# A change to a kernel

A Trainium2 kernel in raw Bass. Each change is traced through the code before it is run; then its result is given, and at the end why.

## The inputs

From the reference program:

~~~python
D_MODEL = 1024
BATCH = 1
SEQ = 256
DEPTH = 2
PLE_DIM = 256
HEAD_DIM = 128
MIX_WIDTH = D_MODEL
N_HEADS_A = MIX_WIDTH // (2 * HEAD_DIM)
A_QK_DIM = HEAD_DIM // 2
A_V_DIM = HEAD_DIM
N_HEADS_B = MIX_WIDTH // (2 * HEAD_DIM)
N_HEADS_C = MIX_WIDTH // HEAD_DIM
ROPE_THETA = 500000.0
ROPE_FRACTION = 4
QBLK = 128
DILATED_PATTERNS = ((128, 1), (512, 4), (2048, 16))
FORGET_BIAS_INIT = 2.0
RMS_EPS = 1e-6
N_EVEN = (DEPTH + 1) // 2
N_ODD = DEPTH // 2
A_QK_WIDTH = N_HEADS_A * 2 * A_QK_DIM
A_V_WIDTH = N_HEADS_A * A_V_DIM
B_WIDTH = N_HEADS_B * HEAD_DIM
EVEN_IN = 2 * A_QK_WIDTH + A_V_WIDTH + 3 * B_WIDTH + N_HEADS_B + MIX_WIDTH
ODD_IN = 4 * MIX_WIDTH
GRID_W = 64
CTX_LEN = 256
HEAD_DIM_2 = 64
A_HEADS = (D_MODEL // HEAD_DIM_2) // 2
A_KV_HEADS = 2
A_WIDTH = A_HEADS * HEAD_DIM_2
B_HEADS = (D_MODEL // HEAD_DIM_2) // 2
B_WIDTH_2 = B_HEADS * HEAD_DIM_2
DECAY_LORA = 64
ICLR_LORA = 64
GATE_LORA = 128
C_HEADS = D_MODEL // HEAD_DIM_2
C_KV_HEADS = 4
def setup_inputs(seed=0):
    out = dict(first_inputs(seed))
    for name, value in second_inputs(seed + 1).items():
        if name != "x":
            out[name + "_2"] = value
    return out
def setup_inputs(seed=0):
    import zlib
    import numpy as np
    out = dict(_drawn_inputs(seed))
    spreads = {}
    factors = {'norm_g': 4.308,
     'b_forget': 64.0,
     'qn_a': 8.0,
     'kn_a': 8.0,
     'qn_b': 8.0,
     'kn_b': 8.0,
     'lam_q1': 8.0,
     'lam_q2': 2.767,
     'subln_g': 8.0,
     'qn_c': 8.0,
     'kn_c': 8.0,
     'b_mod_2': 11.476,
     'q_gain_2': 64.0,
     'k_gain_2': 64.0,
     'rwkv_w2_2': 5.659,
     'rwkv_a0_2': 3.381,
     'rwkv_a2_2': 2.744,
     'rwkv_k_k_2': 64.0,
     'rwkv_k_a_2': 59.576,
     'rwkv_gn_w_2': 64.0,
     'rwkv_gn_b_2': 64.0,
     'sink_2': 177.449,
     'ctx_2': 5.187,
     'c_ctx_2': 5.608,
     'ffn_in_2': 4.73,
     'ffn_out_2': 4.756,
     'rwkv_r_k_2': 8.0,
     'odd_w_in_2': 8.0,
     'odd_w_out_2': 8.0}
    for name, (base, spread) in spreads.items():
        noise = np.random.default_rng([zlib.crc32(name.encode()), seed]).standard_normal(out[name].shape)
        drawn = base * np.exp(spread * noise) if base else spread * noise
        out[name] = __import__('jax').numpy.asarray(drawn.astype(out[name].dtype))
    for name, factor in factors.items():
        out[name] = (out[name] * factor).astype(out[name].dtype)
    return out
~~~

## The kernel

This version passes the check below. Parts that the changes do not touch are left out, as marked.

~~~python
from contextlib import ExitStack
import numpy as np
import concourse.bass as bass
from concourse import mybir
ALU = mybir.AluOpType
ACT = mybir.ActivationFunctionType
F32 = mybir.dt.float32
F32R = mybir.dt.float32r
I32 = mybir.dt.int32
AX_X = mybir.AxisListType.X
P = 128
D = 1024
# ... lines 13 to 16 left out
COLS = 256
TILE = KC * COLS
RING = 3
BANKS = 8
SPLITS = 2
LAST_SPLITS = 5
EARLY = 3
# ... lines 24 to 41 left out
LEVELS = 6
# ... lines 43 to 51 left out
def const_tables():
# ... lines 53 to 76 left out
    count = (dist >= 0) * ((dist <= 128) * 1 + (dist % 4 == 0) + (dist % 16 == 0))
# ... lines 78 to 92 left out
        later, earlier = (b, a) if direction == 0 else (a, b)
        for lvl in range(LEVELS):
# ... lines 95 to 307 left out
def ffn_halves(order, n):
    halves = []
    for at, (name, which, j) in enumerate(order):
# ... lines 311 to 313 left out
        elif name == "ffn_out" and which == n:
            part, j = j
# ... lines 316 to 343 left out
    def next(self):
        self.n += 1
        return (self.n - 1) % BANKS, (self.n - 1) // BANKS
# ... lines 347 to 350 left out
        before = self.seen.get(name, 0)
        self.seen[name] = before + more
        return before
def build(nc, ins, out):
    order = weight_order()
    with ExitStack() as ctx:
        def sb(name, shape, dt=F32, stack=ctx):
            return stack.enter_context(nc.sbuf_tensor(name, shape, dt))
        sems = {}
        def sem(name):
            if name not in sems:
                sems[name] = ctx.enter_context(nc.semaphore(name))
            return sems[name]
        psum = [ctx.enter_context(nc.psum_tensor(f"bank{b}", [P, 512], F32)) for b in range(BANKS)]
        bank_full = [sem(f"bank_full{b}") for b in range(BANKS)]
        bank_free = [sem(f"bank_free{b}") for b in range(BANKS)]
# ... lines 367 to 548 left out
        for way in scan:
# ... lines 550 to 804 left out
        def _(pe):
# ... lines 806 to 813 left out
            def take_bank():
                b, use = turns.next()
                if use:
                    pe.wait_ge(bank_free[b], use)
                return psum[b], bank_full[b]
            done_tiles, last_product = [0], [0]
            def take_tile():
                n = tile_no[0]
                tile_no[0] += 1
                if done_tiles[0]:
                    b, use = last_product[0] % BANKS, last_product[0] // BANKS
                    pe.wait_ge(bank_full[b], use + 1)
# ... lines 826 to 853 left out
            def sum_squares(c, parts, counted=None):
# ... lines 855 to 863 left out
                for t, cols in enumerate(parts):
# ... lines 865 to 892 left out
            def project(name, layer, tok):
                b_w = tally("w_split", KC)
                for c, h in enumerate(window_halves):
# ... lines 896 to 901 left out
                    if c == 3:
                        sum_squares(0, [slice(0, tok)])
                    for kc in range(KC):
                        if c == KC - 1 and kc == KC - 2:
                            sum_squares(ADDED, [slice(0, tok)])
                            sum_squares(KC - 2, [slice(0, tok)])
                        hi, lo = (part[:, kc, :] for part in window_out)
# ... lines 909 to 916 left out
                sum_squares(KC - 1, [slice(0, tok)])
# ... lines 918 to 989 left out
            def rates(w, hf, ms):
                taken = [take_bank() for d in range(2)]
                pe.wait_ge(sem("lora_ready"), 1)
                for k, m in enumerate(ms):
                    for d, (bank, full) in enumerate(taken):
# ... lines 995 to 999 left out
            def blend(layer):
# ... lines 1001 to 1009 left out
                def k_and_values():
# ... lines 1011 to 1029 left out
                    for half, cols in enumerate(token_parts(TOK, True)):
# ... lines 1031 to 1069 left out
                def values():
# ... lines 1071 to 1074 left out
                    for half, (bank, full) in enumerate(taken):
# ... lines 1076 to 1086 left out
                for what, i in blend_order(layer):
# ... lines 1088 to 1102 left out
                    elif what == "pair":
                        if 2 * i < len(units):
                            pe.wait_ge(sem("heads_roped"), b_r + blend_needs(layer, 2 * i))
                        if i == PAIR_LAG + 1:
                            b, use = held["v"]
                            pe.wait_ge(bank_free[b], use + 1)
# ... lines 1109 to 1122 left out
            def attention(us):
                n = len(us)
                b_p, b_t = tally("p_ready", n), tally("pT_ready", n)
                def step(i):
                    if i < n:
# ... lines 1128 to 1130 left out
                        for lhs, rhs, width, more in u.scores:
# ... lines 1132 to 1134 left out
                            for k, (l2, r2) in enumerate(more):
# ... lines 1136 to 1146 left out
                    if i >= 3:
# ... lines 1148 to 1150 left out
                        for k, (p0, dv, pv) in enumerate(u.outs):
                            for a, (kt, v) in enumerate(pv):
# ... lines 1153 to 1157 left out
            def attention_pairs(us):
# ... lines 1159 to 1161 left out
                def step(i):
                    if i < n:
# ... lines 1164 to 1166 left out
                        for k, (_, _, width, _) in enumerate(two[0].scores):
# ... lines 1168 to 1173 left out
                    if i >= lag + 1:
# ... lines 1175 to 1177 left out
                        for b, use in copied[j]:
                            pe.wait_ge(bank_free[b], use + 1)
                        for k in range(len(two[0].outs)):
                            last = len(two[0].outs[k][2]) - 1
                            for a in range(last + 1):
                                for e, u in enumerate(two):
# ... lines 1184 to 1221 left out
            def mixer(layer):
# ... lines 1223 to 1249 left out
                def first_values():
# ... lines 1251 to 1253 left out
                    for kc in range(KC):
                        pe.wait_ge(sem("x_gained"), KC * layer + kc + 1)
                        for m, (bank, full) in enumerate(banks):
# ... lines 1257 to 1281 left out
                for what, i in mixer_order(layer):
# ... lines 1283 to 1292 left out
                    elif what == "unit":
                        if i < len(units):
                            name, count = unit_needs(layer, i)
                            pe.wait_ge(sem(name), done[name] + count)
                            if layer == 0 and i == 8:
                                pe.wait_ge(sem("cum_ready"), 1)
                        if i == 3:
                            b, use = taken["v"]
                            pe.wait_ge(bank_free[b], use + 1)
# ... lines 1302 to 1329 left out
            def ffn(layer, which, tok):
# ... lines 1331 to 1336 left out
                begun = 2 if last_ffn else EARLY
# ... lines 1338 to 1366 left out
                for t, cols in enumerate(parts_of_tokens):
                    late = lags if t == 0 else (0, 0, 0)
                    for at in range(KC + max(late)):
# ... lines 1370 to 1373 left out
                        for n in range(begun):
# ... lines 1375 to 1378 left out
                for n, h in enumerate(halves):
                    if n < begun or (ends and h.kind == "out" and h.c >= KC - 2):
# ... lines 1381 to 1461 left out
            def recurrence():
# ... lines 1463 to 1474 left out
                def read(what, hf, g):
                    n, pick = 2 * (1 - hf) + g, (slice(None), slice(2 * g, 2 * g + 2), half_cols[hf])
# ... lines 1477 to 1482 left out
                        pe.matmul(two(bank[:, :]), blk, homes[0]["rt"][hf][:, 2 * g:2 * g + 2, :], start=True, stop=True).then_inc(full, 1)
                    else:
                        for k in range(2):
                            m = 2 * g + k
                            mm = pe.matmul(bank[:, k * SEQ:(k + 1) * SEQ], s2("g2")[:, m * P:(m + 1) * P],
                                           ph3["lora"][:, 2, half_cols[hf]], start=True, stop=True)
                        mm.then_inc(full, 1)
                def small(product, h, c):
                    bank, lhs, rhs, swapped, part = product
                    r, col = by_head(c), by_head(h)
                    return pe.matmul(part(bank[by_head(c ^ swapped), col]), lhs[r, col], part(rhs[r, col]), start=True, stop=True)
                def product_of(kind, i, d, lvl, bank):
                    way, mt = scan[d], scan[d]["mt"][i % 2]
                    if kind == "inner":
                        return bank, way["b"], way["m"], d, lambda t: t
                    if kind == "inverse":
# ... lines 1499 to 1506 stand in the diff
                    if what == "tokens":
                        for d in range(2):
                            pe.wait_ge(sem(f"decayed{d}"), 1 + i // 2)
                            for name in ("lw", "bt"):
                                bank, full = take_bank()
                                for m in range(4):
                                    mm = pe.transpose(bank[:, m * P:(m + 1) * P], at_pair(d, name, pairs[d])[:, m, :], ident)
                                mm.then_inc(full, 1)
                        return
                    if what == "inner":
                        lvl, d = more
                        beside = beside_inner(lvl, d)
                        if beside:
                            kind, e, at_lvl = beside
                            bank, full = take_bank()
                            wait_for_outer(i, e, at_lvl)
                            second, second_full = product_of(kind, i, e, at_lvl, bank), full
                        bank, full = take_bank()
# ... lines 1525 to 1530 stand in the diff
                                    mm.then_inc(full, 1)
                                if beside:
                                    mm = small(second, h, c)
                                    if (h, c) == (7, 1):
                                        mm.then_inc(second_full, 1)
                        return
                    if what == "outer":
                        lvl, d = more
                        bank, full = take_bank()
# ... lines 1540 to 1545 stand in the diff
                        return
                    if what == "products":
                        k, nth = more
                        if k == 0:
                            near, pair, far = (take_bank() for _ in range(3))
                            for g in range(4):
                                for c in range(2):
                                    rows = [by_head(nth ^ d) for d in range(2)]
                                    bt, kt = ([at_pair(d, name, pairs[d])[rows[d], g, by_head(c)] for d in range(2)] for name in ("bt", "kt"))
                                    here, there, left, right = by_head(c), by_head(1 - c), by_head(g), by_head(4 + g)
                                    groups = ((near, here, left, bt[0], kt[0]), (pair, here, left, bt[1], kt[1]),
                                              (near, here, right, kt[0], bt[0]), (pair, there, right, bt[1], kt[1]),
                                              (far, there, left, kt[1], bt[1]))
                                    for (bank, full), to, at, lhs, rhs in groups:
                                        mm = pe.matmul(bank[to, at], lhs, rhs, start=True, stop=True)
                                        if (g, c) == (3, 1) and not (to is here and at is left):
                                            mm.then_inc(full, 1)
                            return
                        taken = [take_bank() for d in range(2)]
                        for n in range((2, 2, 1)[k]):
                            for g in range(4):
                                for c in range(2):
                                    for d in range(2):
                                        bt, kt, lw, rt = (at_pair(d, name, pairs[d]) for name in ("bt", "kt", "lw", "rt"))
                                        lhs, rhs = (((lw, kt), (lw, rt)), ((bt, rt),))[k - 1][n]
                                        rows = by_head(nth ^ d)
# ... lines 1572 to 1584 left out
                    for d in range(2):
# ... lines 1586 to 1589 left out
                        elif what == "u":
                            pe.wait_ge(sem(f"chunk_x{d}"), n + 1)
                            pe.wait_ge(sem(f"mt_ready{d}"), LEVELS * (i + 1))
# ... lines 1593 to 1681 left out
        def _(act):
# ... lines 1683 to 1689 left out
            def full_bank():
                b, use = turns.next()
                act.wait_ge(bank_full[b], use + 1)
                return psum[b], bank_free[b]
            def wait_read(free):
                act.wait_ge(free, (turns.n - 1) // BANKS + 1)
            def start():
# ... lines 1697 to 1700 left out
                bank, free = full_bank()
# ... lines 1702 to 1710 left out
            def project(name, layer, tok):
                window_weight(2)
                window_weight(3)
                for c in range(KC):
                    if 4 <= c + 3 < KC:
                        window_weight(c + 3)
                    if c == 4:
                        take_sums([slice(0, tok)])
                    square(c, [slice(0, tok)], turns.next())
            out_used, gated = [0], {}
            def out_high(kc, tok):
                nc.scalar.activation(ph2["x_hi"][:, kc, 0:tok], ph2["o"][:, kc, 0:tok], ACT.Copy).then_inc(sem("o_hi_ready"), 1)
# ... lines 1723 to 1730 left out
            def project_parts(tok):
                act.dma_start(c_silu[:], ins["c"]).then_inc(sem("c_in"), 16)
                for kc in range(OUT_FIRST, KC):
                    b, use = gated[0, (kc - OUT_FIRST) // 2]
                    act.wait_ge(bank_free[b], use + 1)
# ... lines 1736 to 1756 left out
            def rates(w, hf, ms):
                other_table()
                to, bias = (sig, "w0") if w == "w2" else (rate, "a0")
                for d in range(2):
                    bank, free = full_bank()
                    for k, m in enumerate(ms):
# ... lines 1763 to 1779 left out
            def blend(layer):
# ... lines 1781 to 1783 left out
                def dense(n):
                    h = halves[n]
                    if h.kind == "shift":
                        bank, _ = full_bank()
                        shifted[h.c] = (turns.n - 1) % BANKS, (turns.n - 1) // BANKS
                        act.wait_ge(sem("keep_ready"), 1)
                        nc.scalar.activation(rec_chunks[h.c], bank[:, :], ACT.Copy, scale=keep[:, h.c:h.c + 1]).then_inc(sem("kept"), 1)
                        return
                    bank, free = full_bank()
                    if layer:
                        nc.scalar.activation(ph4["q"][:, h.c, :], bank[:, :], ACT.Copy,
# ... lines 1795 to 1797 left out
                    else:
                        nc.scalar.activation(ph2[h.kind][:, h.c, :], bank[:, :], ACT.Copy).then_inc(free, 1)
                        wait_read(free)
                def values():
                    for half in range(2 if layer else 1):
                        bank, free = full_bank()
                        v = ph4["v"][:, 2 * half:2 * half + 2, :] if layer else ph2["v"][:, :, :]
                        nc.scalar.activation(v.rearrange("p t c -> p (t c)"), bank[:, :], ACT.Copy).then_inc(free, 1)
                def scaled_k(m):
                    b, use = shifted[4 + m]
                    act.wait_ge(bank_free[b], use + 1)
                    link(nc.scalar.activation(kk[:, m, :], ph3["k"][:, m, :], ACT.Copy, scale=param("k_k", m)))
                def lora():
                    b, use = shifted[14]
                    act.wait_ge(bank_free[b], use + 1)
# ... lines 1813 to 1860 left out
            def root_of_sums(t, cols):
                b, use = sums[t]
                r = rstd[:, cols]
                act.wait_ge(bank_full[b], use + 1)
                nc.scalar.activation(r, psum[b][:, 0:cols.stop - cols.start], ACT.Ln, scale=1.0 / D,
# ... lines 1866 to 1875 left out
            def square_part(c, t, came=None):
                if came is not None:
                    b, use = came
                    act.wait_ge(bank_free[b], use + 1)
# ... lines 1880 to 1894 left out
            def square(c, parts, came):
# ... lines 1896 to 1898 left out
                begun, tok = 0, parts[-1].stop
                if c == KC - 1:
                    added[0] += ADDED
                    if len(parts) > 1:
# ... lines 1903 to 1905 left out
                        begun = SEQ
                act.wait_ge(bank_free[b], use + 1)
                nc.scalar.activation(squares[c][:, begun:tok], x[:, c, begun:tok], ACT.Square).then_inc(sem("squares"), 1)
            added = [0]
            def split_high(halves, n, used, place=split_half, private=EARLY, slots=SPLITS):
# ... lines 1911 to 1914 left out
                nc.scalar.activation(place(n)[0][:, 0:h.nk, :], raw_half(h), ACT.Copy).then_inc(sem("w_hi_ready"), 1)
            def split_high_last(halves, n, used):
# ... lines 1917 to 1920 left out
                nc.scalar.activation(last_half(n)[0][:, 0:h.nk // 2], raw_last(h), ACT.Copy).then_inc(sem("w_hi_ready"), 1)
            def norm_stage(kind, which, tok, summed):
                exp_and_ln()
                if not summed:
# ... lines 1925 to 1927 left out
                    take_sums([slice(0, tok)])
                    act.wait_ge(sem("params_in"), 16)
                by_token = token_parts(tok, parted_norm(kind, tok))
                begun = EARLY
                if kind == "split" and tok == TOK:
                    begun = early_splits(which)
                    if begun == 0:
                        split_high(halves_of[0], 0, 0)
                        begun = 1
                for t, cols in enumerate(by_token):
# ... lines 1938 to 1944 left out
                if kind in ("split", "mixed"):
# ... lines 1946 to 1949 left out
                    for n in range(KC * len(by_token)):
                        kc, part = n % KC, by_token[n // KC]
                        act.wait_ge(sem("x_scaled"), b + n + 1)
                        for k in range(part.start // SEQ, part.stop // SEQ):
                            cols = slice(k * SEQ, (k + 1) * SEQ)
# ... lines 1955 to 1958 left out
                        nc.scalar.activation(x_hi[:, kc, part], scaled[:, kc, part], ACT.Copy).then_inc(sem("x_hi_ready"), 1)
# ... lines 1960 to 1963 left out
                        if begun < EARLY and n in (0, 2):
# ... lines 1965 to 1967 left out
            def heads_of_blend(steps):
                held = {}
                def step(what, i):
# ... lines 1971 to 1977 left out
                    elif what == "root":
                        b, use = held[i]
                        r, half_square = rs2[:, i % 2, :], ms2[:, i % 2, :]
                        act.wait_ge(bank_full[b], use + 1)
                        link(nc.scalar.activation(r, psum[b][:, :], ACT.Ln, scale=1.0 / st.dim, bias=param("eps")))
# ... lines 1983 to 1986 left out
            def head_norms(steps, ready=None):
                def step(what, i):
                    if not steps[i].gain:
                        return
                    if what == "square":
                        if ready is not None:
                            b, use = ready(i)
                            act.wait_ge(bank_free[b], use + 1)
# ... lines 1995 to 2000 left out
            def attention(us):
# ... lines 2002 to 2004 left out
                def step(i):
                    if i < n:
                        b, use = turns.next()
                    if 2 <= i < n + 2:
                        u = us[i - 2]
                        bank, free = full_bank()
                        nc.scalar.activation(u.bufs["pT"][:, (i - 2) % 2, 0:u.width], bank[:, 0:u.width], ACT.Copy).then_inc(sem("pT_ready"), 1)
                        act.wait_ge(sem("pT_ready"), b_t + i - 1)
                        act.nop().then_inc(free, 1)
                    if i < n:
# ... lines 2015 to 2017 left out
                        for k in range(u.parts):
                            last = nc.scalar.activation(u.bufs["p"][:, i % 3, k * w:(k + 1) * w], psum[b][:, k * w:(k + 1) * w], ACT.Exp,
                                                        bias=stats[:, i % 4, k:k + 1],
                                                        accum_out=stats[:, i % 4, 2 + k:3 + k])
                        last.then_inc(bank_free[b], 1)
                        act.wait_ge(bank_free[b], use + 1)
                        act.nop().then_inc(sem("exp_ready"), 1)
                    if i >= 3:
                        u = us[i - 3]
                        bank, free = full_bank()
# ... lines 2028 to 2030 left out
                        nc.scalar.activation(u.dst, bank[p0:p0 + dv, 0:k * P].rearrange("p (k t) -> p k t", k=k),
                                             ACT.Copy).then_inc(free, 1)
                return step, came_out
            def attention_pairs(us):
# ... lines 2035 to 2037 left out
                def step(i):
                    taken = [turns.next() for _ in range(2)] if i < n else []
                    if i >= lag + 1:
                        u = us[2 * (i - lag - 1)]
                        bank, free = full_bank()
# ... lines 2043 to 2046 left out
                        nc.scalar.activation(dst, src, ACT.Copy).then_inc(done, 1)
                    if lag <= i < n + lag:
                        for e in range(2):
                            u = us[2 * (i - lag) + e]
                            bank, free = full_bank()
                            nc.scalar.activation(u.bufs["pT"][:, e, 0:u.keys], bank[:, 0:u.keys], ACT.Copy).then_inc(free, 1)
                    for e, (b, _) in enumerate(taken):
# ... lines 2054 to 2056 left out
                        for k in range(u.parts):
                            last = nc.scalar.activation(u.bufs["p"][:, (2 * i + e) % slots, k * w:(k + 1) * w],
                                                        psum[b][:, k * w:(k + 1) * w], ACT.Exp, bias=stats[:, at, k:k + 1],
                                                        accum_out=stats[:, at, 2 + k:3 + k])
                        last.then_inc(bank_free[b], 1)
# ... lines 2062 to 2065 left out
            def mixer(layer):
# ... lines 2067 to 2076 left out
                def value_out(h):
                    _, _, m, c = halves[h]
                    b, use = evicted[h]
                    act.wait_ge(bank_full[b], use + 1)
                    nc.scalar.activation(ph1["v"][:, m, c * COLS:(c + 1) * COLS], psum[b][:, 0:COLS], ACT.Copy,
                                         scale=token_root[:, m:m + 1]).then_inc(bank_free[b], 1)
                def dense(h):
# ... lines 2084 to 2086 left out
                    if kind == "v":
                        evicted[h] = turns.next()
                        waiting.append(h)
                        if h == ROOTS_AFTER:
                            bank, free = full_bank()
                            nc.scalar.activation(token_root, bank[:, 0:2], ACT.Copy).then_inc(free, 1)
# ... lines 2093 to 2098 left out
                    bank, free = full_bank()
                    evicted[h] = (turns.n - 1) % BANKS, (turns.n - 1) // BANKS
                    if kind == "heads":
                        nc.scalar.activation(ph1["q"][:, c, :], bank[:, 0:SEQ], ACT.Copy).then_inc(free, 1)
                    elif h <= SILU_AFTER[layer]:
                        nc.scalar.activation(ph1["z"][:, c, :], bank[:, 0:SEQ], ACT.Copy).then_inc(free, 1)
# ... lines 2105 to 2113 left out
                def forget():
                    exp_and_ln()
                    bank, free = full_bank()
# ... lines 2117 to 2121 left out
                def silu():
                    other_table()
                    b, use = evicted[raw[-1]]
                    act.wait_ge(bank_free[b], use + 1)
# ... lines 2126 to 2141 left out
            def leave(layer):
                b_u, b_x = tally("gate_used", KC), tally("x_embedded", KC)
                at = len(halves_first[layer]) - 2 * KC
                for g in range(KC // 2):
                    act.wait_ge(sem("gated"), KC // 2 * layer + g + 1)
                    nc.scalar.activation(o_parts[0][:, 2 * g:2 * g + 2, :], ph1["o"][:, 2 * g:2 * g + 2, :],
                                         ACT.Copy).then_inc(sem("outputs_hi"), 1)
                for c in range(KC):
                    bank, free = full_bank()
                    nc.scalar.activation(hn[:, c, 0:SEQ], bank[:, 0:SEQ], ACT.Copy).then_inc(free, 1)
                def sum_high(c):
                    b, use = came[c]
                    act.wait_ge(bank_free[b], use + 1)
                    nc.scalar.activation(ph1["x_hi"][:, c, :], x[:, c, 0:SEQ], ACT.Copy).then_inc(sem("sums_hi"), 1)
# ... lines 2156 to 2163 left out
                def embedded(c):
# ... lines 2165 to 2172 left out
                    if layer == 0:
                        if c == 0:
                            act.wait_ge(sem("outputs_split"), KC // 2)
                        nc.scalar.activation(x_gained[:, c, :], hn[:, c, 0:SEQ], ACT.Copy,
# ... lines 2177 to 2179 left out
                for c in range(KC):
# ... lines 2181 to 2184 left out
                    bank, free = full_bank()
# ... lines 2186 to 2193 left out
            def ffn(layer, which, tok):
# ... lines 2195 to 2203 left out
                for n, h in enumerate(halves):
# ... lines 2205 to 2212 left out
                    if h.kind == "gate":
                        bank, free = full_bank()
# ... lines 2215 to 2217 left out
                    elif h.kind == "up":
                        turns.next()
                        act.wait_ge(sem("product_ready"), b_p + h.c + 1)
                        nc.scalar.activation(ph5["h_hi"][:, h.c, 0:tok], ffn_hidden[:, h.c % 2, 0:tok],
                                             ACT.Copy).then_inc(sem("hidden_hi"), 1)
# ... lines 2223 to 2251 left out
            def recurrence():
                def tokens_of_v(t):
                    bank, free = full_bank()
                    nc.scalar.activation(ph3["vt"][:, t, :], bank[:, :], ACT.Copy).then_inc(free, 1)
                    wait_read(free)
                    act.nop().then_inc(sem("vt_ready"), 1)
                def read(what, hf, g):
                    n, pick = 2 * (1 - hf) + g, (slice(None), slice(2 * g, 2 * g + 2), half_cols[hf])
# ... lines 2260 to 2276 left out
                def step(d, what, i, *more):
                    halves, way = wkv_halves(d), scan[d]
                    if what == "tokens":
                        if i >= 2:
                            act.wait_ge(sem(f"state_ready{d}"), 1 + 2 * (i - 1))
                        for dst in (way["ktok"][i % 2], way["btok"][i % 2]):
                            bank, free = full_bank()
                            nc.scalar.activation(dst, bank[:, :], ACT.Copy).then_inc(free, 1)
                            wait_read(free)
                        act.nop().then_inc(sem(f"tok_ready{d}"), 1)
                    elif what == "products" and more[0] == 0:
                        if i:
                            act.wait_ge(sem(f"mt_ready{d}"), LEVELS * i)
                        half = more[1] ^ d
                        cols = slice(256 * half, 256 * half + 256)
                        bank, free = full_bank()
                        if d == 0:
                            nc.scalar.activation(way["nt"][:, cols], bank[:, 0:256], ACT.Copy).then_inc(sem("nt_ready0"), 1)
                        else:
                            pair = bank[:, :].rearrange("p (n t) -> p n t", n=2)
                            nc.scalar.activation(ph3["temps"][:, 0:2, cols], pair, ACT.Copy).then_inc(free, 1)
                            wait_read(free)
                            act.nop().then_inc(sem("nt_ready1"), 1)
                            turns.next()
                    elif what == "inner":
                        lvl, one = more
                        if d != one:
                            return
# ... lines 2305 to 2312 stand in the diff
                        r = slice(c * C, (c + 1) * C)
                        bank, free = full_bank()
                        nc.scalar.activation(way["x"][r, :], bank[r, :], ACT.Copy).then_inc(sem(f"chunk_x{d}"), 1)
                        act.wait_ge(sem(f"chunk_x{d}"), n + 1)
                        act.nop().then_inc(free, 1)
                    elif what == "u":
                        n, c = 2 * i + more[0], halves[more[0]]
                        r = slice(c * C, (c + 1) * C)
                        bank, free = full_bank()
                        nc.scalar.activation(way["u"][r, :], bank[r, :], ACT.Copy, scale=-1.0).then_inc(sem(f"chunk_u{d}"), 1)
                        act.wait_ge(sem(f"chunk_u{d}"), n + 1)
                        act.nop().then_inc(free, 1)
                    elif what == "outer":
                        if d == more[1]:
                            turns.next()
                    else:
                        turns.next()
# ... lines 2330 to 2364 left out
        def _(dve):
# ... lines 2366 to 2372 left out
            def full_bank():
                b, use = turns.next()
                dve.wait_ge(bank_full[b], use + 1)
                return psum[b], bank_free[b]
# ... lines 2377 to 2380 left out
            def modulate(t, parts=range(4), products=ms2):
                layer, j = t // MOD_TILES, t % MOD_TILES
                for part in parts:
                    if part % 2 == 0:
                        dve.wait_ge(sem(f"mod_rows_in{part // 2}"), 16 * (t + 1))
                    if t in (0, MOD_AFTER_SCAN) and part == 0:
                        dve.wait_ge(sem("c_silu_ready"), 2 if t else 1)
                    dst = modv[:, layer].rearrange("p v k c -> p (v k) c")[:, 2 * j + part // 2, part % 2:part % 2 + 1]
                    if part % 2 == 0 or layer_ends(layer, j // 4) == 2:
                        link(V.scalar_tensor_tensor(products[:].rearrange("p a b -> p (a b)"), mod_rows[:, part // 2, :], 1.0,
                                                    c_silu[:, part % 2, :], ALU.mult, ALU.mult, accum_out=dst))
                    if part % 2:
                        dve.nop().then_inc(sem("mod_rows_used"), 1)
                    if part == 3 and j % 4 == 3:
# ... lines 2395 to 2403 left out
            def beside():
                if (t := side.take()) is not None:
                    modulate(t)
            def start():
                b, use = turns.next()
                dve.wait_ge(bank_free[b], use + 1)
                link(V.tensor_tensor(lam[:, 4:5], lam[:, 3:4], lam[:, 2:3], ALU.subtract))
                link(V.tensor_scalar(lam[:, 5:6], lam[:, 4:5], -LAM_INIT, None, ALU.add))
                for k, (name, by) in enumerate((("qn_a", 64 ** -0.5), ("qn_b", 128 ** -0.5), ("qn_c", 128 ** -0.5),
# ... lines 2413 to 2417 left out
            def mean(v, tok, scale, eps_value):
                bank, free = full_bank()
# ... lines 2420 to 2425 left out
            def mean_of_sums(t, cols):
                b, use = sums[t]
                sums_read[0] += 1
                dve.wait_ge(bank_full[b], use + 1)
                dve.wait_ge(sem("sums_read"), sums_read[0])
                link(V.tensor_scalar(ms2[:, 0, cols], psum[b][:, 0:cols.stop - cols.start], 1.0 / D, EPS, ALU.mult, ALU.add))
                dve.nop().then_inc(bank_free[b], 1)
# ... lines 2433 to 2472 left out
            def norm(kind, which, tok, summed=None):
                summed = kind != "gain" if summed is None else summed
                if not summed:
# ... lines 2476 to 2478 left out
                    take_sums([slice(0, tok)])
# ... lines 2480 to 2503 left out
                for n, (kc, cols) in enumerate(chunks):
# ... lines 2505 to 2524 left out
            def shift(c):
                bank, free = full_bank()
# ... lines 2527 to 2534 left out
            def project(name, layer, tok):
                split_low(window_halves, 2, window_half)
                split_low(window_halves, 3, window_half)
                for c in range(KC):
                    if 4 <= c + 3 < KC:
                        split_low(window_halves, c + 3, window_half)
                    if c == 4:
                        take_sums([slice(0, tok)])
                    bank, free = full_bank()
                    gated_add(bank, free, layer, 5, c, [slice(0, tok)])
# ... lines 2545 to 2553 left out
            def project_parts(tok):
                for kc in range(OUT_FIRST, KC):
                    out_low(kc, tok)
                for c in range(KC):
# ... lines 2558 to 2561 left out
                    if c < KC - 2:
                        bank, free = full_bank()
# ... lines 2564 to 2654 left out
            def gated_part(c, t):
                b, use = last_came["later" if t else c]
                m, cols = c - KC + 2, slice(t * SEQ, (t + 1) * SEQ)
                layer, v = last_gate["at"]
                dve.wait_ge(bank_full[b], use + 1)
                src = psum[b][:, (m if t else 0) * SEQ:((m if t else 0) + 1) * SEQ]
# ... lines 2661 to 2663 left out
                else:
                    added.then_inc(bank_free[b], 1)
# ... lines 2666 to 2674 left out
            def gated_add(bank, free, layer, v, c, parts):
                for k in range(parts[-1].stop // SEQ):
                    cols = slice(k * SEQ, (k + 1) * SEQ)
# ... lines 2678 to 2699 left out
            def heads_of_blend(steps):
                held = {}
                b_roots = tally("blend_roots", sum(st.gain is not None for st in steps))
                def step(what, i):
# ... lines 2704 to 2706 left out
                    elif what == "root" and st.gain:
# ... lines 2708 to 2710 left out
                        dve.wait_ge(bank_full[b], use + 1)
                        link(V.scalar_tensor_tensor(t, psum[b][:, :], st.dim * EPS, t, ALU.add, ALU.mult))
                        dve.nop().then_inc(bank_free[b], 1)
# ... lines 2714 to 2734 left out
            def attention(us):
# ... lines 2736 to 2738 left out
                def largest(i):
                    if i < n:
                        u = us[i]
                        bank, free = full_bank()
                        src = bank[:, 0:u.width].rearrange("p (k w) -> p k w", k=u.parts)
                        if u.mask is not None:
                            part = src[:, :, u.mask_at:u.mask_at + u.mask.shape[2]]
                            link(V.tensor_tensor(part, part, u.mask, ALU.add))
# ... lines 2747 to 2772 left out
            def attention_pairs(us):
                n = len(us) // 2
                lag, read, slots = PAIR_LAG, {}, 2 * PAIR_LAG + 2
                def largest(i):
                    read[i] = []
                    for e in range(2):
                        u = us[2 * i + e]
                        bank, _ = full_bank()
                        read[i].append(((turns.n - 1) % BANKS, (turns.n - 1) // BANKS))
                        src = bank[:, 0:u.width].rearrange("p (k w) -> p k w", k=u.parts)
                        if u.mask is not None:
                            part = src[:, :, u.mask_at:u.mask_at + u.mask.shape[2]]
                            link(V.tensor_tensor(part, part, u.mask, ALU.add))
                        V.tensor_reduce(stats[:, (2 * i + e) % 4, 0:u.parts], src, AX_X, ALU.max, negate=True).then_inc(sem("pair_max"), 1)
                def rescaled(i):
                    u, at = us[2 * i], 2 * i % 4
                    for b, use in read[i]:
                        dve.wait_ge(bank_free[b], use + 1)
# ... lines 2791 to 2797 left out
                def step(i):
# ... lines 2799 to 2802 left out
                    if i >= lag + 1:
                        u = us[2 * (i - lag - 1)]
                        if u.bufs is ph4:
                            bank, free = full_bank()
# ... lines 2807 to 2815 left out
            def mixer(layer):
# ... lines 2817 to 2819 left out
                evicted, beside = {}, [None]
# ... lines 2821 to 2828 left out
                def products(h):
                    kind, _, m, _ = halves[h]
                    if kind != "heads":
                        if m == 0:
                            beside[0] = side.take()
                        if beside[0] is not None:
                            modulate(beside[0], [2 * m, 2 * m + 1], ph1["products"])
                def rope_tables():
# ... lines 2837 to 2843 left out
                    for k, name in enumerate(("freq_a", "freq_c")):
# ... lines 2845 to 2848 left out
                        for part in (hi, mid, lo):
                            link(V.scalar_tensor_tensor(sin, ph1["turn"][:], -part, sin, ALU.mult, ALU.add))
# ... lines 2851 to 2882 left out
                for g in range(KC // 2):
                    if 25 + 2 * g <= SILU_AFTER[layer]:
                        dve.wait_ge(sem("z_ready"), b_z + 2 * g + 2)
                    else:
# ... lines 2887 to 2889 left out
                        dve.wait_ge(bank_free[b], use + 1)
                    b, use = came_out[last_unit[g]]
                    dve.wait_ge(bank_free[b], use + 1)
                    o, z = (ph1[name][:, 2 * g:2 * g + 2, :] for name in ("o", "z"))
                    V.tensor_tensor(o, o, z, ALU.mult).then_inc(sem("gated"), 1)
            def leave(layer):
# ... lines 2896 to 2908 left out
                for c in range(KC):
                    split_low(halves_first[layer], at + c + 2, first_half)
                    bank, free = full_bank()
# ... lines 2912 to 2915 left out
                for c in range(KC):
# ... lines 2917 to 2922 left out
                    for b, use in (held[c], turns.next()):
                        dve.wait_ge(bank_free[b], use + 1)
# ... lines 2925 to 2930 left out
            def ffn(layer, which, tok):
# ... lines 2932 to 2939 left out
                for n, h in enumerate(halves):
# ... lines 2941 to 2959 left out
                    elif h.kind == "up":
                        bank, free = full_bank()
# ... lines 2962 to 2966 left out
                    else:
# ... lines 2968 to 2974 left out
                        if h.k0 + h.nk == FFC and not (ends and h.c >= KC - 2):
# ... lines 2976 to 2978 left out
                            dve.wait_ge(bank_full[b], use + 1)
                            gated_add(psum[b], bank_free[b], layer, 2 if which == 0 else 8, h.c, next_parts)
# ... lines 2981 to 2985 left out
            def recurrence():
                def two(t):
                    return t.rearrange("p (k t) -> p k t", k=2)
                def bonus(hf):
                    for g in range(2):
                        v = ph3["v"][:, 2 * g:2 * g + 2, half_cols[hf]]
                        bank, free = full_bank()
                        V.tensor_tensor(v, two(bank[:, :]), v, ALU.mult).then_inc(free, 1)
                def read(what, hf, g):
                    pick = (slice(None), slice(2 * g, 2 * g + 2), half_cols[hf])
                    y = y_sum[pick]
                    if what == "centre":
                        if g == 0:
                            dve.nop().then_inc(sem("y_ready"), 1)
                        bank, free = full_bank()
# ... lines 3001 to 3009 left out
                    elif what == "gate":
                        dve.wait_ge(sem("y_affine"), 2 * (1 - hf) + g + 1)
                        link(V.tensor_tensor(y, y, ph3["v"][pick], ALU.add))
                        bank, free = full_bank()
# ... lines 3014 to 3019 left out
                begun = set()
                def update(i, kind, d, lvl):
                    inverse = kind == "inverse"
                    parity = d if inverse else 1 - d
                    part = blocks(scan[d]["m"] if inverse else scan[d]["mt"][i % 2], lvl, parity)
                    bank, free = full_bank()
                    link(V.tensor_tensor(part, part, blocks(bank[:, :], lvl, parity), ALU.subtract))
                    dve.nop().then_inc(free, 1)
                    dve.nop().then_inc(sem(f"m_ready{d}" if inverse else f"mt_ready{d}"), 1)
                def step(d, what, i, *more):
                    way, st = scan[d], scan[d]["state"]
                    nt, m, mt, b = way["nt"], way["m"], way["mt"][i % 2], way["b"]
# ... lines 3032 to 3034 left out
                    elif what == "products":
                        k, nth = more
                        half = nth ^ d
                        cols = slice(256 * half, 256 * half + 256)
                        if k == 0 and d == 1:
                            turns.next()
                        bank, free = full_bank()
                        if k == 0:
                            dve.wait_ge(sem(f"nt_ready{d}"), 2 * i + nth + 1)
                            link(V.tensor_tensor(four(m[:, cols]), four(bank[:, 256:512] if d == 0 else bank[:, 0:256]), wkv_mask(d, LEVELS)[:, 0:4, :], ALU.mult))
                            dve.nop().then_inc(free, 1)
                            if nth:
                                V.tensor_tensor(eight(mt), eight(nt), wkv_mask(d, 0), ALU.mult)
                                link(V.scalar_tensor_tensor(eight(m), eight(m), -1.0, eye8, ALU.mult, ALU.add))
                                V.tensor_tensor(eight(b), eight(way["nt_for_b"]), wkv_mask(d, 1), ALU.mult)
# ... lines 3050 to 3052 left out
                        else:
                            parts = (((way["kkt"], LEVELS + 1), (way["rkt"], LEVELS + 2)), ((way["rbt"], LEVELS + 2),))[k - 1]
# ... lines 3055 to 3061 left out
                    elif what == "inner":
                        lvl, one = more
                        if d != one:
                            return
                        beside = beside_inner(lvl, d)
# ... lines 3067 to 3125 left out
def _tile(w, k0, nk, j):
    out = np.zeros((P, KC, COLS), np.float32)
    part = w[k0 * P:(k0 + nk) * P, j * COLS:(j + 1) * COLS]
# ... lines 3129 to 3209 left out
~~~

## The check

Each version is built for the chip and then run in the instruction-level simulator with its race detector on. The run must end, and the outputs must be finite and agree with the reference within bounds. A version can fail by a data race, a semaphore race, a deadlock, NaN or inf, wrong values, a read of memory that it has not written, or a refusal by the build. The simulator fills memory that was never written with NaN and refuses most reads of bytes that still belong to an earlier tile.

## Change 1, to the kernel above

~~~diff
--- before.py
+++ after.py
@@ -1499,8 +1499,10 @@
                         return bank, mt, way["t1"], d, lambda t: blocks(t, lvl, d)
                     return bank, way["t1"], mt, 0, lambda t: blocks(t, lvl, 1 - d)
                 def wait_for_outer(i, d, lvl):
-                    pe.wait_ge(sem(f"inner_ready{d}"), (LEVELS - 1) * i + lvl)
+                    pe.wait_ge(sem(f"inner_ready{d}"), 2 * ((LEVELS - 1) * i + lvl) - 1)
                     pe.wait_ge(sem(f"mt_ready{d}"), LEVELS * i + lvl)
+                def wait_for_last_heads(i, d, lvl):
+                    pe.wait_ge(sem(f"inner_ready{d}"), 2 * ((LEVELS - 1) * i + lvl))
                 vt = ph3["vt"]
                 def step(what, i, *more):
                     pairs = [wkv_pairs(d)[i] for d in range(2)]
@@ -1525,6 +1527,8 @@
                         pe.wait_ge(sem(f"m_ready{d}"), (LEVELS - 1) * i + lvl)
                         own = product_of("inner", i, d, lvl, bank)
                         for h in range(8):
+                            if h == 4 and beside:
+                                wait_for_last_heads(i, e, at_lvl)
                             for c in range(2):
                                 mm = small(own, h, c)
                                 if (h, c) == (7, 1):
@@ -1540,6 +1544,8 @@
                         wait_for_outer(i, d, lvl)
                         own = product_of("transposed", i, d, lvl, bank)
                         for h in range(8):
+                            if h == 4:
+                                wait_for_last_heads(i, d, lvl)
                             for c in range(2):
                                 mm = small(own, h, c)
                         mm.then_inc(full, 1)
@@ -2305,8 +2311,9 @@
                         if beside_inner(lvl, d):
                             turns.next()
                         bank, free = full_bank()
-                        nc.scalar.activation(way["t1"], bank[:, :], ACT.Copy).then_inc(sem(f"inner_ready{d}"), 1)
-                        act.wait_ge(sem(f"inner_ready{d}"), (LEVELS - 1) * i + lvl)
+                        for cols in (slice(0, 256), slice(256, 512)):
+                            nc.scalar.activation(way["t1"][:, cols], bank[:, cols], ACT.Copy).then_inc(sem(f"inner_ready{d}"), 1)
+                        act.wait_ge(sem(f"inner_ready{d}"), 2 * ((LEVELS - 1) * i + lvl))
                         act.nop().then_inc(free, 1)
                     elif what == "x":
                         n, c = 2 * i + more[0], halves[more[0]]
~~~

### Trace

1. The diff, hunk by hunk.
 - Hunk 1 (PE helpers): `wait_for_outer` changes its `inner_ready{d}` target from `(LEVELS - 1) * i + lvl` to twice that less 1. A new helper, `wait_for_last_heads`, waits for twice that value.
 - Hunk 2 (PE "inner"): with `beside` set, a wait through the new helper precedes head 4, with arguments `i, e, at_lvl`.
 - Hunk 3 (PE "outer"): the same wait precedes head 4, with `i, d, lvl`.
 - Hunk 4 (ACT "inner"): one 512-column copy from PSUM into `way["t1"]` becomes two 256-column copies, each incrementing `inner_ready{d}` by 1. The wait of ACT itself goes to the doubled value, before the increment of `free`.

2. Counts, hunks 1 and 4. `LEVELS` is 6, so the old constant gives five inner copies per `i`. The old `act.wait_ge(..., (LEVELS - 1) * i + lvl)` sat directly after the increment, so copy number 5i+lvl is the one just issued and `lvl` begins at 1. The new count after that copy is 2(5i+lvl), and after its first half 2(5i+lvl)-1.
 - First trip, i=0, lvl=1: halves bring 1 and 2; PE waits for 1, then 2; ACT waits for 2.
 - Middle, i=0, lvl=3: halves bring 5 and 6; waits are 5, 6 and 6.
 - End of i=0, lvl=5: 9 and 10. Next, i=1, lvl=1: 11 and 12, and the formula gives 2·6-1=11 and 12.
 No gap and no overlap appears between `i` values.

3. Can the odd value be met by the wrong half? Value 2k-1 requires 2k-1 increments of `inner_ready{d}`. The printed increments all come from this ACT step, one semaphore per direction. The Trainium skill's PSUM page describes the ScalarE queue as strict FIFO, with engine-attached updates firing on completion. Beyond that, ACT waits for 2k before it goes on, so nothing of copy k+1 can count towards copy k. Within a copy the loop issues `slice(0, 256)` first, so the odd count stands for columns 0 to 255. The odd wait therefore has one meaning.

4. Do heads 0 to 3 read only columns 0 to 255 of `t1`? `small` takes `r, col = by_head(c), by_head(h)` and reads `lhs[r, col]` and `part(rhs[r, col])`. Eight heads lie across a 512-column bank, so `by_head(h)` is 64 columns: head 3 ends at 256 and head 4 starts there. The products code agrees, with `left, right = by_head(g), by_head(4 + g)` beside `slice(256 * half, 256 * half + 256)`.
 For "inverse" the operands are `mt` and `way["t1"]`, with `blocks(t, lvl, d)` applied after the head's slice. For "transposed" they are `way["t1"]` as lhs and `mt` as rhs, where `blocks` touches the `mt` slice. In neither case does `t1` get indexed outside the head's own 64 columns. `by_head(c ^ swapped)` moves only the output partitions. Both partition halves are covered, because each ACT copy spans `[:, cols]`, all 128 partitions.

5. Are heads 4 to 7 guarded at every use? In "outer", the wait stands at `h == 4`, ahead of both `c` values, so (4,0) onwards follows 2(5i+lvl). In "inner", the second product's matmul for a head is `mm = small(second, h, c)`, inside the `c` loop under the same `h`, so it too follows the wait. `e` and `at_lvl` are unpacked under `if beside:`, and the new condition is `h == 4 and beside`, so an undefined name is not reached. The `own` product of "inner" reads `way["b"]` and `way["m"]`, not `t1`; it merely stands behind the wait.
 The printed calls of `wait_for_outer` are these two, and each has its partner wait.

6. Does the new wait inside a head loop close a cycle? For the beside case, PE has issued heads 0 to 3 of both products when it waits for the second half of `t1` of `e`. That half is the very next ACT instruction after the half PE has already been released by; no wait stands between the two activations. Their source bank was filled by an earlier inner product of `e`, whose `bank_full` ACT had already passed. ACT needs nothing from the current PE step. In "outer" the same holds for `d`. The doubled ACT wait depends only on ACT's own two copies. No cycle forms.

7. Is the PSUM source bank safe while ACT still reads its second half? PE may now begin the second or transposed product earlier. Its output goes to banks from `take_bank`, which waits `bank_free[b]` for the previous use. The inner source bank gets its `free` from `act.nop()` only after `act.wait_ge(..., 2 * (...))`, so both reads have completed. The nop is a sequencer instruction, but the wait in front of it makes completion sure. PE's simultaneous write is thus in another bank, and the PSUM rule on collisions by bank × quadrant is kept.

8. Write after read on `t1`. Could the next copy overwrite columns 0 to 255 while PE still reads the old ones? Each half of the next copy stands behind the same `full_bank()` as the former single copy, whose increment comes from the last matmul (7,1) of the next inner product for that direction. The TensorE page has matmuls starting and completing in program order, so every product issued before it has read its `t1`. The diff moves no step in PE order, so the earliest next write keeps its condition. The exact sequence of steps and the body of `beside_inner` are left out; that sequence is unchanged.

9. Readers of the products. `update` subtracts from `m` or `mt` only after `full_bank()`. Those increments remain on the last matmul: `mm.then_inc(second_full, 1)` at (7,1), and `mm.then_inc(full, 1)` after the outer loop. Both lie behind the full `t1` wait, so DVE starts on no partial product. The `mt_ready` wait stays in `wait_for_outer`, ahead of head 0, and covers all of `mt`; it was not weakened by the split.

10. Legality. Each new activation reads 256 fp32 columns of one bank and writes 256 columns in SBUF, starting at byte 0 or 1024 of the source, aligned. `way["t1"]` is already sliced in `small`, so `[:, cols]` is an accepted form. Every column is written before its first reader. No space is added.

11. Left-out consumers of `inner_ready{d}` (for instance 1593 to 1681 or 3067 to 3125) cannot be checked; no printed line shows one. DVE's printed dependence goes through `bank_full`.

12. Weighing. Counts, head columns, PSUM release and product completion all agree, and no printed line leads to a race or a stall. The riskiest new access is PE reading `t1` heads 0 to 3 while ACT writes columns 256 to 511; `wait_for_last_heads` at `h == 4`, with the `by_head(h)` slice in `small`, closes it. The residual risk is an unseen wait on the old count. The forecast is that the version passes.

Verdict before the run: it passes the check (chance of passing: 91 in 100).

### Result

The version passed the check.

## Why change 1 passed

A near version failed with a data race:

~~~text
PsumBankConflict: PSUM bank conflict (core 0): Activation READ(bank6) and the earlier PE WRITE(bank6) both use PSUM bank 6, partitions 0-31, and nothing orders them: the earlier instruction is PE instruction #4258 and engine Activation is only synchronized with PE instructions through #4251.
Prior Instruction I-6540 :  PE Matmult out=[dt.float32@bank6_set+448:[[512, 64], [1, 64]]] in=[dt.float32@rec_temps_set+1472:[[4096, 64], [1, 64]], dt.float32@rec_temps_set+1984:[[4096, 64], [1, 64]]] start_tensor_calc=True stop_tensor_calc=True tile_size=(64, 64) tile_position=(0, 0) 
[cut]
~~~

From that version to this one:

~~~diff
--- before.py
+++ after.py
@@ -1532,6 +1532,4 @@
                             for c in range(2):
                                 mm = small(own, h, c)
-                                if (h, c) == (3, 1):
-                                    mm.then_inc(sem(f"first_heads{d}"), 1)
                                 if (h, c) == (7, 1):
                                     mm.then_inc(full, 1)
@@ -2313,12 +2311,9 @@
                         if beside_inner(lvl, d):
                             turns.next()
-                        b, use = turns.next()
-                        nth = (LEVELS - 1) * i + lvl
-                        for part, (begun, count) in enumerate(((sem(f"first_heads{d}"), nth), (bank_full[b], use + 1))):
-                            cols = slice(256 * part, 256 * part + 256)
-                            act.wait_ge(begun, count)
-                            nc.scalar.activation(way["t1"][:, cols], psum[b][:, cols], ACT.Copy).then_inc(sem(f"inner_ready{d}"), 1)
-                        act.wait_ge(sem(f"inner_ready{d}"), 2 * nth)
-                        act.nop().then_inc(bank_free[b], 1)
+                        bank, free = full_bank()
+                        for cols in (slice(0, 256), slice(256, 512)):
+                            nc.scalar.activation(way["t1"][:, cols], bank[:, cols], ACT.Copy).then_inc(sem(f"inner_ready{d}"), 1)
+                        act.wait_ge(sem(f"inner_ready{d}"), 2 * ((LEVELS - 1) * i + lvl))
+                        act.nop().then_inc(free, 1)
                     elif what == "x":
                         n, c = 2 * i + more[0], halves[more[0]]
~~~

The risky place is ACT's read of the inner product's bank while PE still writes other columns of it. This version takes the bank through `full_bank()`, whose `act.wait_ge(bank_full[b], use + 1)` is met only by the increment on the matmul at `(h, c) == (7, 1)`. Matmuls complete in program order (TensorE page), so the whole bank is written before either 256-column copy starts. Only the SBUF side is split: PE reads heads 0 to 3 of `t1` after the odd count and heads 4 to 7 after the even one.

The near version also split the PSUM side. It put `mm.then_inc(sem(f"first_heads{d}"), 1)` at `(3, 1)` and let ACT copy columns 0 to 255 on that count. The message shows ACT reading bank6 with PE ordered only through #4251, while #4258 writes bank6 at +448, 64 columns on partitions 0-31 among others. Column 448 is head 7, likely its first `c`.

The rule comes from the message and the PSUM page alike: two engines on one bank × 32-partition quadrant must be ordered, disjoint columns included. On the chip that page measures `PSUM_COLLISION` and wrong reads. This version avoids that pair because its wait covers the last matmul.

The trace in hindsight. The decisive points are spread over steps 6 and 7: ACT had already passed `bank_full` before either copy, and the bank is freed only after the doubled wait. Steps 2 to 4 hold on recount: 2(5i+lvl)-1 and 2(5i+lvl) give 1 and 2, 9 and 10, 11 and 12, and head 4 starts at column 256. Step 7 weighs PE's next bank rather than this bank's own unfinished writes, the danger the near version met. Step 8 rested on an unseen step order and step 11 on unseen consumers of `inner_ready{d}`; the pass settles both for the simulator.

To carry over. When a copy out of PSUM is split so that consumers start earlier, check that the first part still waits for the last matmul into that bank and quadrant; disjoint columns give no protection.
